# A change to a kernel

A Trainium2 kernel in raw Bass for eight cores. Each change is traced through the code before it is run; then its result is given, and at the end why.

## The inputs

From the reference program:

~~~python
D_MODEL = 2048
BATCH = 2
SEQ = 8192
DEPTH = 1
CHUNK = 64
D_MIX = D_MODEL
CONV_WIDTH = D_MIX // 2
CONV_HEADS = 8
CONV_HEAD_DIM = CONV_WIDTH // CONV_HEADS
CONV_K = 3
POOL_WIDTH = D_MIX - CONV_WIDTH
POOL_WINDOWS = (2, 4, 8, 16)
N_POOL_GROUPS = len(POOL_WINDOWS)
POOL_GROUP_DIM = POOL_WIDTH // N_POOL_GROUPS
IN_PROJ_WIDTH = 3 * CONV_WIDTH + POOL_WIDTH
D_FF = ((8 * D_MODEL // 3 + 255) // 256) * 256
EPS = 1e-6
kernel_name = "hybrid_shortconv_multiscale_pool_block"
def setup_inputs(seed: int = 0) -> dict:
    key = jax.random.key(seed)
    ks = jax.random.split(key, 16)
    L = DEPTH
    def nrm(k, shape, fan_in):
        return jax.random.normal(k, shape, jnp.float32) * (fan_in ** -0.5)
    def gain(k, shape):
        return 1.0 + 0.05 * jax.random.normal(k, shape, jnp.float32)
    return {
        "x": jax.random.normal(ks[0], (BATCH, SEQ, D_MODEL), jnp.float32),
        "ln_mix_pre": gain(ks[1], (L, D_MODEL)),
        "w_in": nrm(ks[2], (L, D_MODEL, IN_PROJ_WIDTH), D_MODEL),
        "conv_w": nrm(ks[3], (L, CONV_K, CONV_WIDTH), CONV_K),
        "pool_w": nrm(ks[4], (L, N_POOL_GROUPS, POOL_GROUP_DIM, POOL_GROUP_DIM), POOL_GROUP_DIM),
        "pool_scale": gain(ks[5], (L, POOL_WIDTH)),
        "w_out": nrm(ks[6], (L, D_MIX, D_MODEL), D_MIX),
        "ln_mix_post": gain(ks[7], (L, D_MODEL)),
        "ln_ffn_pre": gain(ks[8], (L, D_MODEL)),
        "w_gate": nrm(ks[9], (L, D_MODEL, D_FF), D_MODEL),
        "w_up": nrm(ks[10], (L, D_MODEL, D_FF), D_MODEL),
        "w_down": nrm(ks[11], (L, D_FF, D_MODEL), D_FF),
        "ln_ffn_post": gain(ks[12], (L, D_MODEL)),
    }
~~~

## The kernel

This version passes the check below. Parts that the changes do not touch are left out, as marked.

~~~python
import numpy as np
import concourse.bass as bass
import concourse.mybir as mybir
from concourse.bass_utils import run_bass_kernel_spmd
from contextlib import ExitStack
F32 = mybir.dt.float32
BF16 = mybir.dt.bfloat16
AF = mybir.ActivationFunctionType
ALU = mybir.AluOpType
N_CORES = 8
D = 2048
KC = 16
TT = 512
NTILE = 4
TOK = 2048
HALO = 16
DFF = 5632
FC = 44
EPS = 1e-6
NCONST = 160
C_G0, C_G1, C_G2, C_G3, C_CONV, C_PSC, C_INV = 0, 16, 32, 48, 64, 88, 96
STD_P = 3
class Count:
    def __init__(self, sem):
        self.sem, self.n, self.value = sem, 0, {}
    def tick(self, *events):
        self.n += 1
        for ev in events:
            self.value[ev] = self.n
        return 1
    def landed(self, *events):
        self.n += 16
        for ev in events:
            self.value[ev] = self.n
        return 16
    def at(self, *event):
        return self.value[event] if PASS["real"] else 1
    def has(self, *event):
        return event in self.value
PASS = {"real": False}
class Nothing:
    def then_inc(self, sem, n):
        return self
class Queue:
    def __init__(self, engine):
        self.engine, self.past = engine, {}
    def wait_ge(self, sem, value):
        if self.engine is None or self.past.get(sem.name, 0) >= value:
            return
        self.past[sem.name] = value
        self.engine.wait_ge(sem, value)
    def matmul(self, out, **kw):
        return self.engine.matmul(out, **kw) if self.engine is not None else Nothing()
    def activation(self, **kw):
        return self.engine.activation(**kw) if self.engine is not None else Nothing()
    def tensor_tensor(self, **kw):
        return self.engine.tensor_tensor(**kw) if self.engine is not None else Nothing()
    def tensor_scalar(self, **kw):
        return self.engine.tensor_scalar(**kw) if self.engine is not None else Nothing()
    def scalar_tensor_tensor(self, **kw):
        return self.engine.scalar_tensor_tensor(**kw) if self.engine is not None else Nothing()
    def memset(self, ap, value):
        return self.engine.memset(ap, value) if self.engine is not None else Nothing()
    def dma_start(self, **kw):
        return self.engine.dma_start(**kw) if self.engine is not None else Nothing()
class Ring:
    def __init__(self, slots):
        self.slots, self.turn, self.of, self.before, self.holder = list(slots), 0, {}, {}, {}
        self.kept = set()
    def take(self, *key, lo=0, keep=False):
        for _ in range(len(self.slots) + 1):
            if self.turn < lo:
                self.turn = lo
            s = self.slots[self.turn]
            self.turn = (self.turn + 1) % len(self.slots)
            if s not in self.kept:
                break
        else:
            raise RuntimeError("no buffer is free")
        if keep:
            self.kept.add(s)
        self.of[key], self.before[key] = s, self.holder.get(s)
        self.holder[s] = key
        return s
    def give(self, *key):
        self.kept.discard(self.of[key])
    def restart(self):
        self.turn, self.holder, self.kept = 0, {}, set()
def std_plan():
    plan, ns, nx, ng = {}, 0, 0, 0
    for m in range(1, 8 * STD_P + 1):
        st, x1, xg, closed = [], [], [], False
        if m >= 2:
            while ns < KC and 8.6 + 1.45 * ns < 1.73 * m:
                st.append(ns)
                ns += 1
                closed = ns == KC
            while nx < min(KC, ns + 4):
                x1.append(nx)
                nx += 1
            if ns == KC:
                for _ in range(3):
                    if ng < KC:
                        xg.append(ng)
                        ng += 1
        plan[m] = (st, closed, x1, xg)
    assert ns == KC
    return plan, list(range(ng, KC))
STD_PLAN, STD_REST = std_plan()
N_ACC = 3
J0 = 2
SEQ = [(par, j) for par in (0, 1) for j in range(J0)] + [(par, j) for j in range(J0, 8) for par in (0, 1)]
TAIL_PAIRS = [6, 7, 5, 0, 1, 2, 3, 4]
STEP = {pj: s for s, pj in enumerate(SEQ)}
POOLED = [s for s in range(16) if SEQ[s][1] % 2 == 1]
YP_AT = {s: s + 2 if SEQ[s][1] >= J0 or SEQ[s][0] == 1 else s + 1 for s in POOLED}
YP = {n: [s for s in POOLED if YP_AT[s] == n] for n in range(18)}
PST = {n: [s for s in POOLED if YP_AT[s] + 1 == n] for n in range(18)}
GROUPS = [(kind, f) for f in range(STD_P, 22) for kind in ("g", "u")]
NG = len(GROUPS)
CONV_OUT_AT = [3, 4, 5, 7, 8, 9, 11, 12]
N_CONV_GU = 24
STD_F = [list(range(STD_P)), list(range(STD_P - 1, -1, -1))]
HALVES = [[(f, e2) for f in STD_F[par] for e2 in range(2)] for par in range(2)]
def std_unit(p, par, f, z):
    return ("std", p, par if f == 0 else 0, f, z)
def unit_stages():
# ... lines 128 to 140 left out
    slot, before, before_sums, before_isums, turn, holder = {}, {}, [], [], [0, 1, 2, 3, 4], {}
    for st in stages:
# ... lines 143 to 151 left out
        if st[0] in ("std", "gu"):
# ... lines 153 to 158 left out
STAGES, SLOT, BEFORE, BEFORE_SUMS, BEFORE_ISUMS = unit_stages()
PLACE = {st: n for n, st in enumerate(STAGES)}
def build_program():
    nc = bass.Bass("TRN2", target_bir_lowering=False)
    xt = nc.dram_tensor("xt", [NTILE, 128, KC, TT], F32, kind="ExternalInput").ap()
    xhalo_d = nc.dram_tensor("xhalo_d", [128, KC, HALO], F32, kind="ExternalInput").ap()
    consts_d = nc.dram_tensor("consts", [128, NCONST], F32, kind="ExternalInput").ap()
    w_in_d = nc.dram_tensor("wst_in", [16, 128, 4096], F32, kind="ExternalInput").ap()
    pool_w_d = nc.dram_tensor("pool_w", [4, 256, 256], F32, kind="ExternalInput").ap()
    w_out_d = nc.dram_tensor("wst_out", [8, 128, 4096], F32, kind="ExternalInput").ap()
    w_gu_d = nc.dram_tensor("wst_gu", [44, 128, 4096], F32, kind="ExternalInput").ap()
    w_dn_d = nc.dram_tensor("wst_dn", [8, 128, 11264], F32, kind="ExternalInput").ap()
    yT = nc.dram_tensor("yT", [NTILE, 128, KC, TT], F32, kind="ExternalOutput").ap()
    wo_bf = nc.dram_tensor("wo_bf", [8, 128, 4096], BF16, kind="Internal").ap()
    wd_bf = nc.dram_tensor("wd_bf", [8, 128, 11264], BF16, kind="Internal").ap()
    rsd = nc.dram_tensor("rsd", [2, 128, TT], F32, kind="Internal").ap()
    pool_w_v = pool_w_d.rearrange("g (kc p) j -> p g kc j", p=128)
    with ExitStack() as es:
        def sb(name, shape, dt):
            return es.enter_context(nc.sbuf_tensor(name, shape, dt))
        def count(name):
            return Count(es.enter_context(nc.semaphore(name)))
        XG = sb("XG", [128, 56, TT], BF16)
        F0 = sb("F0", [128, FC, TT], BF16)
        F1 = sb("F1", [128, FC, TT], BF16)
        units = [sb(f"unit{i}", [128, 4096], BF16) for i in range(5)]
        Tt = [sb(f"tt{i}", [128, TT], F32) for i in range(10)]
# ... lines 186 to 193 left out
        banks = [es.enter_context(nc.psum_tensor(f"bank{i}", [128, TT], F32)) for i in range(8)]
        mm, ac, dv = count("mm_done"), count("act_done"), count("vec_done")
        unit_in = [count(f"unit_in{i}") for i in range(5)]
        x_in = [[count(f"x{w}_in{i}") for i in range(8)] for w in range(2)]
# ... lines 198 to 212 left out
        def ps(*key):
            return banks[bank_ring.of[key]]
        def sqv(*key):
            i = sq_ring.of.get(key, 0)
            return Tt[7 + i // 2][:].bitcast(BF16)[:, (i % 2) * TT:(i % 2 + 1) * TT]
        def sc(*key):
            return Tt[sc_ring.of.get(key, 4)]
        def gt(*key):
            return Tt[gt_ring.of.get(key, 0)]
        def cst(c):
            return consts[:, c:c + 1]
        def f32v(ap):
            return ap.bitcast(F32).rearrange("p a b -> p (a b)")
        def xg(par, k):
            return XG[:, 16 * par + k, :]
        def mixed(par, k):
            if par == 0:
                return XG[:, 32 + k, :]
            return XG[:, 48 + k, :] if k < 8 else F0[:, k - 8, :]
        def ffv(par, i):
            if par:
                lo = 2 * i if i < 4 else 2 * i + 4
                return f32v(F0[:, lo:lo + 2, :])
            if i < 12:
                return f32v(XG[:, 32 + 2 * i:34 + 2 * i, :])
            return f32v(XG[:, 2 * i:2 * i + 2, :])
        def ffv2(par, n):
            if par == 0:
                t, lo = XG, 32 + 4 * n if n < 6 else 4 * n
            else:
                t, lo = F0, 4 * n if n < 2 else 4 * n + 4
            return t[:, lo:lo + 4, :].bitcast(F32).rearrange("p (k a) b -> p k (a b)", a=2)
        def xs(k, where=0):
            return f32v(F0[:, 12 + 2 * k:14 + 2 * k, :]) if where == 0 else f32v(XG[:, 16 + 2 * k:18 + 2 * k, :])
        def xs2(n, where=0):
            t = F0[:, 12 + 4 * n:16 + 4 * n, :] if where == 0 else XG[:, 16 + 4 * n:20 + 4 * n, :]
            return t.bitcast(F32).rearrange("p (k a) b -> p k (a b)", a=2)
        def x1v(i):
            return f32v(XG[:, 2 * i:2 * i + 2, :])
        def x1v2(n):
            return XG[:, 4 * n:4 * n + 4, :].bitcast(F32).rearrange("p (k a) b -> p k (a b)", a=2)
        def nxb(i):
            return f32v((F0, F1)[i // 2][:, 40 + 2 * (i % 2):42 + 2 * (i % 2), :])
        def mov(i):
            return f32v(F1[:, 2 * i:2 * i + 2, :])
        def wide(i):
            return f32v(F1[:, 32 + 3 * i:35 + 3 * i, :])[:, 0:528]
        def vbuf(par, j):
            return f32v(F0[:, 24:27, :])[:, 0:528] if par == 1 and j >= J0 else wide(1)
        def PL(i):
            return F1[:, 12 + i, :]
        poolw = F0[:, 8:12, :].rearrange("p a b -> p (a b)").rearrange("p (g k n) -> p g k n", g=4, k=2)
        def ffa(par, f):
            return (F0, F1)[par][:, f, :]
        def unit(st):
            return units[SLOT[st]]
        def unit_at(st):
            return unit_in[SLOT[st]]
        def quad(st, n):
            return unit(st)[:, 1024 * n:1024 * n + 1024]
        def SQ(z, n):
            return units[4][:, (2 * z + n) * 1024:(2 * z + n + 1) * 1024]
        def XB(lo):
            return XG[:, lo:lo + 8, :]
        IT1, IT2, IT3 = F0[:, 36:44, :], F1[:, 20:28, :], F0[:, 28:36, :]
        def IT4(lo, hi):
            if hi <= 4:
                return F1[:, 28 + lo:28 + hi, :]
            t = Tt[lo // 2 - 2][:].bitcast(BF16).rearrange("p (k n) -> p k n", n=TT)
            return t[:, lo % 2:lo % 2 + hi - lo, :]
        def csq(i):
            t = Tt[(3, 6)[(i // 2) % 2]][:].bitcast(BF16)
            return t[:, (i % 2) * TT:(i % 2 + 1) * TT]
        def tensor_program(q):
            def bank(*key, keep=False):
                b = bank_ring.take(*key, keep=keep)
                old = bank_ring.before[key]
                if old is not None and ac.has("bank", *old):
                    q.wait_ge(ac.sem, ac.at("bank", *old))
                if old is not None and dv.has("bank", *old):
                    q.wait_ge(dv.sem, dv.at("bank", *old))
                return banks[b]
            def unit_ready(st):
                q.wait_ge(unit_at(st).sem, unit_at(st).at(*st))
            def ones_mm(out, rhs, first, end):
                return q.matmul(out, lhsT=ones[:], rhs=rhs, start=first, stop=end)
            def first_norm(t):
                b = bank("x_stat", t, keep=True)
                for kc in range(KC):
                    src = ac if kc % 2 == 0 else dv
                    q.wait_ge(src.sem, src.at("x_sq", t, kc))
                    ones_mm(b[:], sqv("x_sq", t, kc), kc == 0, kc == KC - 1).then_inc(
                        mm.sem, mm.tick(("x_stat", t, kc), ("sq", "x_sq", t, kc)))
                bank_ring.give("x_stat", t)
            def in_stage(p):
                def cols(s):
                    j = SEQ[s][1]
                    u0, u1 = ("in", p, j, 0), ("in", p, j, 1)
                    return (("C", u0, 0), ("u", u0, 1), ("v", u1, 0), ("B", u1, 1))
                def wv(st, k, col):
                    o = (2 * col + k // 8) * 1024 + (k % 8) * 128
                    return unit(st)[:, o:o + 128]
                def halos(s, keep=False):
                    b = bank("halo", s, keep=keep)
                    q.wait_ge(dv.sem, dv.at("xgh"))
                    for hi, (name, st, col) in enumerate(cols(s)[:3]):
                        unit_ready(st)
                        for k in range(KC):
                            i = q.matmul(b[:, 16 * hi:16 * hi + HALO], lhsT=wv(st, k, col), rhs=xgh[:, k, :],
                                         start=k == 0, stop=k == KC - 1)
                    i.then_inc(mm.sem, mm.tick(("halo", s)))
                def M(s, part):
                    par, j = SEQ[s]
                    if p == 0 and s == 0:
                        if part == 1:
                            return
                        bs = {c[0]: bank("in", p, s, c[0]) for c in cols(s)}
                        for two in (cols(s)[:2], cols(s)[2:]):
                            unit_ready(two[0][1])
                            for k in range(KC):
                                q.wait_ge(dv.sem, dv.at("xg", p, par, k))
                                for name, st, col in two:
                                    i = q.matmul(bs[name][:], lhsT=wv(st, k, col), rhs=xg(par, k), start=k == 0, stop=k == KC - 1)
                                    if k == KC - 1:
                                        i.then_inc(mm.sem, mm.tick(("in", p, s, name)))
                    else:
                        for name, st, col in cols(s)[2 * part:2 * part + 2]:
                            b = bank("in", p, s, name)
                            unit_ready(st)
                            for k in range(KC):
                                q.wait_ge(dv.sem, dv.at("xg", p, par, k))
                                i = q.matmul(b[:], lhsT=wv(st, k, col), rhs=xg(par, k), start=k == 0, stop=k == KC - 1)
                            done = [("in", p, s, name)]
                            if par == 1 and name == "B":
                                done += [("unit", "in", p, j, 0), ("unit", "in", p, j, 1)]
                            i.then_inc(mm.sem, mm.tick(*done))
                    if p == 0 and par == 0 and part == 0:
                        halos(s)
                def stats(s):
                    for x in PST[s]:
                        pool_stats(p, x)
                    if s >= 1:
                        head_stats(p, s - 1)
                    for x in YP[s]:
                        pool_mm(p, x)
                def plain(s, col):
                    par, j = SEQ[s]
                    name, st, c = cols(s)[col]
                    b = bank("in", p, s, name)
                    unit_ready(st)
                    for k in range(KC):
                        i = q.matmul(b[:], lhsT=wv(st, k, c), rhs=xg(par, k), start=k == 0, stop=k == KC - 1)
                    done = [("in", p, s, name)]
                    if par == 1 and name == "B":
                        done.append(("unit", "in", p, j, 1))
                        if j == 7:
                            done.append(("in_done", p, 1))
                    i.then_inc(mm.sem, mm.tick(*done))
# ... lines 371 to 395 left out
                    q.wait_ge(dv.sem, dv.at("ic22", p, j))
                    product(a, quad(st, 3), lambda k: IT4(k, k + 1)[:, 0, :], False, ("in", p, s, "u"), ("unit", "in", p, j, 0))
                    bank_ring.give("ia", p, j)
                    plain(s, 3)
                    if p == 0:
                        bank_ring.give("halo", s)
                for s in range(16):
                    if SEQ[s][1] >= J0:
                        if SEQ[s][0] == 0:
                            seven(s)
                        else:
                            plain(s, 2)
                            stats(s)
                            plain(s, 3)
                        continue
                    M(s, 0)
                    stats(s)
                    if p == 0 and s == 1:
                        first_norm(1)
                    if p == 1 and s == 0:
                        acc_stats("rs3", 0, 1)
                    M(s, 1)
            def head_stats(p, s):
                par, j = SEQ[s]
                b = bank("hst", p, s)
                q.wait_ge(ac.sem, ac.at("y_sq", p, s))
                ones_mm(b[:], sqv("y_sq", p, s), True, True).then_inc(mm.sem, mm.tick(("hst", p, s), ("sq", "y_sq", p, s)))
            def pool_mm(p, s):
                par, j = SEQ[s]
                g = j // 2
                for e2 in range(2):
                    b = bank("yp", p, s, e2)
                    q.wait_ge(dv.sem, dv.at("pl", p, par, j))
                    q.wait_ge(poolw_in.sem, poolw_in.at("poolw", p))
                    for k in range(2):
                        i = q.matmul(b[:], lhsT=poolw[:, g, k, e2 * 128:(e2 + 1) * 128], rhs=PL(4 * par + (2 * g + k) % 4),
                                     start=k == 0, stop=k == 1)
                    i.then_inc(mm.sem, mm.tick(("yp", p, s, e2)))
            def pool_stats(p, s):
                b = bank("pst", p, s)
                for e2 in range(2):
                    q.wait_ge(ac.sem, ac.at("yp_sq", p, s, e2))
                    ones_mm(b[:], sqv("yp_sq", p, s, e2), e2 == 0, e2 == 1).then_inc(
                        mm.sem, mm.tick(("pst", p, s, e2), ("sq", "yp_sq", p, s, e2)))
            def acc_stats(what, p, par):
                b = bank(what, p, par)
                q.wait_ge(dv.sem, dv.at("acc_out", what, p, par))
                ones_mm(b[:], sqv("acc_out", what, p, par), True, True).then_inc(
                    mm.sem, mm.tick((what, p, par), ("sq", "acc_out", what, p, par)))
            def chain_stat(p, par, i):
                b = bank("cst", p, par, keep=True) if i == 0 else ps("cst", p, par)
                q.wait_ge(ac.sem, ac.at("x1_sq", p, par, i))
                ones_mm(b[:], csq(i), i == 0, i == KC - 1).then_inc(mm.sem, mm.tick(("cst", p, par, i)))
                if i == KC - 1:
                    bank_ring.give("cst", p, par)
            def out_tile(p, par):
                def block(i, lo, hi):
                    st = ("out", p, par, i // 2)
                    b = bank("out", p, par, i, keep=hi < KC) if lo == 0 else ps("out", p, par, i)
                    unit_ready(st)
                    w = unit(st)[:, :].rearrange("p (k n) -> p k n", n=256)
                    for k in range(lo, hi):
                        q.wait_ge(dv.sem, dv.at("mixed", p, par, k))
                        inst = q.matmul(b[:], lhsT=w[:, k, (i % 2) * 128:(i % 2 + 1) * 128], rhs=mixed(par, k),
                                        start=k == 0, stop=k == KC - 1)
                    if hi == KC:
                        bank_ring.give("out", p, par, i)
                        inst.then_inc(mm.sem, mm.tick(("out", p, par, i), ("unit", *st)))
# ... lines 464 to 484 left out
            def std_tile(p, par):
                m = 0
                for f in STD_F[par]:
                    for e2 in range(2):
                        for z in range(2):
# ... lines 490 to 492 left out
                            for h in range(2):
# ... lines 494 to 499 left out
                                if par == 0:
# ... lines 501 to 503 left out
                                    for x in STD_PLAN[m][0]:
                                        chain_stat(p, 1, x)
            def product(b, lhs, rhs, first, *done):
                for k in range(8):
                    i = q.matmul(b[:], lhsT=lhs[:, k * 128:(k + 1) * 128], rhs=rhs(k),
                                 start=first and k == 0, stop=k == 7, skip_group_check=not first)
                i.then_inc(mm.sem, mm.tick(*done))
            def xgk(lo):
                return lambda k: XG[:, lo + k, :]
            def gu_fast(p):
                for n in range(NG + 1):
# ... lines 515 to 541 left out
                    if p == 0 and 2 <= n < 34:
                        t, kc = divmod(n - 2, KC)
                        b = bank("nx_stat", t, keep=True) if kc == 0 else ps("nx_stat", t)
                        q.wait_ge(ac.sem, ac.at("nx_sq", t, kc))
                        ones_mm(b[:], sqv("nx_sq", t, kc), kc == 0, kc == KC - 1).then_inc(
                            mm.sem, mm.tick(("nx_stat", t, kc), ("sq", "nx_sq", t, kc)))
                        if kc == KC - 1:
# ... lines 549 to 585 left out
        def scalar_program(q):
            def act(func, out, in_, *done, scale=1.0, bias=0.0):
                if func == AF.Copy:
                    return q.activation(out=out, in_=in_, func=func).then_inc(ac.sem, ac.tick(*done))
                return q.activation(out=out, in_=in_, func=func, scale=scale, bias=bias).then_inc(ac.sem, ac.tick(*done))
            def rsqrt(bank_key, n, out, *done):
                cols = out.shape[1]
                act(AF.Ln, out, ps(*bank_key)[:, 0:cols], ("bank", *bank_key), scale=1.0 / n, bias=EPS)
                q.wait_ge(ac.sem, ac.n)
                act(AF.Exp, out, out, *done, scale=-0.5)
            def sq_take(*key, lo=0):
                sq_ring.take(*key, lo=lo)
                old = sq_ring.before[key]
                if old is not None:
                    src = mm if mm.has("sq", *old) else dv
                    q.wait_ge(src.sem, src.at("sq", *old))
                return sqv(*key)
            def sc_take(*key):
                sc_ring.take(*key)
                old = sc_ring.before[key]
                if old is not None:
                    q.wait_ge(dv.sem, dv.at("sc", *old))
                return sc(*key)
            def gt_take(*key):
                gt_ring.take(*key)
                old = gt_ring.before[key]
                if old is not None:
                    q.wait_ge(dv.sem, dv.at("gt", *old))
                return gt(*key)
            def first_norm(t):
                for kc in range(KC):
                    if kc % 2 == 0:
                        out = sq_take("x_sq", t, kc)
                        q.wait_ge(x_in[0][kc // 2].sem, x_in[0][kc // 2].at("x", t, kc // 2))
                        act(AF.Square, out, xs(kc), ("x_sq", t, kc))
                    else:
                        sq_ring.take("x_sq", t, kc)
                q.wait_ge(mm.sem, mm.at("x_stat", t, KC - 1))
                rsqrt(("x_stat", t), D, Tt[t][:], ("x_rs", t))
            def heads(p, s):
                out = sc_take("head", p, s)
                q.wait_ge(mm.sem, mm.at("hst", p, s))
                rsqrt(("hst", p, s), 128, out[:], ("head", p, s))
            def pool_evac(p, s):
                for e2 in range(2):
                    q.wait_ge(mm.sem, mm.at("yp", p, s, e2))
                    if s > POOLED[0]:
                        q.wait_ge(dv.sem, dv.at("pool", p, POOLED[POOLED.index(s) - 1], e2))
                    act(AF.Copy, mov(4 + e2), ps("yp", p, s, e2)[:], ("yp", p, s, e2))
                    out = sq_take("yp_sq", p, s, e2)
                    act(AF.Square, out, ps("yp", p, s, e2)[:], ("yp_sq", p, s, e2), ("bank", "yp", p, s, e2))
            def pools(p, s):
                out = sc_take("pool", p, s)
                q.wait_ge(mm.sem, mm.at("pst", p, s, 1))
                rsqrt(("pst", p, s), 256, out[:], ("pool_rs", p, s))
            def in_stage(p):
                def folds(s):
                    par, j = SEQ[s]
                    if j >= J0 and par == 0:
                        q.wait_ge(mm.sem, mm.at("iP1", p, j))
                        q.wait_ge(dv.sem, dv.at("cu", p, s - 1))
                        act(AF.Copy, mov(0), ps("ia", p, j)[:], ("is1", p, j))
                        q.wait_ge(mm.sem, mm.at("iP5", p, j))
                        act(AF.Copy, Tt[9][:], ps("ib", p, j)[:], ("is5", p, j))
                        q.wait_ge(mm.sem, mm.at("iP6", p, j))
                        act(AF.Copy, Tt[6][:], ps("ia", p, j)[:], ("ih2", p, j))
# ... lines 652 to 675 left out
                def E1(s):
# ... lines 677 to 681 left out
                    elif s >= 1:
                        q.wait_ge(dv.sem, dv.at("pl", p, *SEQ[3 if s > 3 else s - 1]))
                    if p == 1 and s == 2 * J0 + 1:
                        q.wait_ge(y_out[5].sem, y_out[5].at("y", 0, 1, 5))
# ... lines 686 to 700 left out
                def y_square(s):
                    out = sq_take("y_sq", p, s)
                    q.wait_ge(dv.sem, dv.at("y", p, s))
                    act(AF.Square, out, mov(2 + s % 2), ("y_sq", p, s))
                if p == 1:
                    q.wait_ge(dv.sem, dv.at("xg", 1, 1, KC - 1))
                for s in range(16):
                    if p == 0 and s == 1:
# ... lines 709 to 723 left out
            def acc_rsqrt(what, p, par, out):
                q.wait_ge(mm.sem, mm.at(what, p, par))
                rsqrt((what, p, par), D, out[:], (what, p, par))
            def evac(what, p, par, i, out):
                key = (what, p, par, i)
                q.wait_ge(mm.sem, mm.at(*key))
                if i == 0:
                    act(AF.Square, Tt[2][:], ps(*key)[:], ("e_sq", *key))
                else:
                    sq = sq_take("e_sq", *key)
                    act(AF.Square, sq, ps(*key)[:], ("e_sq", *key))
                act(AF.Copy, out, ps(*key)[:], ("e", *key), ("bank", *key))
                if i == KC - 1:
                    sq_ring.take("acc_out", {"out": "rs1", "dn": "rs3"}[what], p, par)
# ... lines 738 to 752 left out
            def chain_sq(p, par, i):
                if i >= 4:
                    q.wait_ge(mm.sem, mm.at("cst", p, par, i - 4))
                q.wait_ge(dv.sem, dv.at("x1", p, par, i))
                act(AF.Square, csq(i), xs(i, par), ("x1_sq", p, par, i))
            def chain_rsqrt(p, par):
                q.wait_ge(mm.sem, mm.at("cst", p, par, KC - 1))
                rsqrt(("cst", p, par), D, Tt[1][:], ("rs2", p, par))
# ... lines 761 to 780 left out
                def silu(n):
                    f, e2 = HALVES[par][n]
                    if n >= 2:
                        f0, e0 = HALVES[par][n - 2]
                        q.wait_ge(dv.sem, dv.at("ff", p, par, 2 * f0 + e0))
                    elif par == 1:
                        q.wait_ge(dv.sem, dv.at("ff", p, 0, 4 + n))
                    q.wait_ge(mm.sem, mm.at("std", p, par, f, e2, 0))
                    act(AF.Silu, Tt[(4, 9)[n % 2]][:], ps("std", p, par, f, e2, 0)[:], ("silu", p, par, n),
                        ("bank", "std", p, par, f, e2, 0))
# ... lines 791 to 806 left out
                def fin(n, bank_key, idx):
                    if GROUPS[n][0] == "g":
                        act(AF.Silu, gt_take("gsilu", p, n, idx)[:], ps(*bank_key)[:], ("gsilu", p, n, idx), ("bank", *bank_key))
# ... lines 810 to 845 left out
            def evac_dn(p, par, i):
                if i == 0:
                    if par == 0:
                        q.wait_ge(dv.sem, dv.at("ff", p, 0, FC - 1))
                        q.wait_ge(rs_io[1].sem, rs_io[1].at("rs_out", 1))
                    else:
                        q.wait_ge(dv.sem, dv.at("acc_out", "rs3", p, 0))
                evac("dn", p, par, i, ffv(par, i))
            def dn_tile(p, par):
                for c in range(8):
                    if par == 1 and c == 0:
                        acc_rsqrt("rs3", p, 0, Tt[3])
                    if c >= 1:
                        evac_dn(p, par, 2 * c - 2)
                        evac_dn(p, par, 2 * c - 1)
                evac_dn(p, par, 14)
                evac_dn(p, par, 15)
# ... lines 863 to 877 left out
            acc_rsqrt("rs3", 1, 1, Tt[3])
        def vector_program(q):
            def tt(out, in0, in1, op, *done):
                return q.tensor_tensor(out=out, in0=in0, in1=in1, op=op).then_inc(dv.sem, dv.tick(*done))
            def stt(out, in0, scalar, in1, op1, *done):
                return q.scalar_tensor_tensor(out=out, in0=in0, scalar=scalar, in1=in1, op0=ALU.mult, op1=op1).then_inc(
                    dv.sem, dv.tick(*done))
            def own():
                q.wait_ge(dv.sem, dv.n)
            def first_norm(t):
                for kc in range(1, KC, 2):
                    old = sq_ring.before.get(("x_sq", t, kc))
                    if old is not None:
                        src = mm if mm.has("sq", *old) else ac
                        q.wait_ge(src.sem, src.at("sq", *old))
                    q.wait_ge(x_in[0][kc // 2].sem, x_in[0][kc // 2].at("x", t, kc // 2))
                    tt(sqv("x_sq", t, kc), xs(kc), xs(kc), ALU.mult, ("x_sq", t, kc))
                q.wait_ge(ac.sem, ac.at("x_rs", t))
                for kc in range(KC):
                    stt(xg(t, kc), xs(kc), cst(C_G0 + kc), Tt[t][:], ALU.mult, ("xg", 0, t, kc))
            def heads(p, s):
                par, j = SEQ[s]
                q.wait_ge(ac.sem, ac.at("head", p, s))
                q.wait_ge(dv.sem, dv.at("y", p, s))
                tt(mixed(par, j), mov(2 + s % 2), sc("head", p, s)[:], ALU.mult, ("mixed", p, par, j), ("sc", "head", p, s))
            def pools(p, s):
                par, j = SEQ[s]
                q.wait_ge(ac.sem, ac.at("pool_rs", p, s))
                for e2 in range(2):
                    c = j - 1 + e2
                    if p == 1 and par == 1 and c < 8:
                        q.wait_ge(y_out[c // 4].sem, y_out[c // 4].at("y", 0, 1, c // 4))
                    stt(mixed(par, 8 + c), mov(4 + e2), cst(C_PSC + c), sc("pool", p, s)[:], ALU.mult,
                        ("mixed", p, par, 8 + c), ("pool", p, s, e2), ("sc", "pool", p, s))
            def window_sums(p, s):
# ... lines 913 to 941 left out
            def in_stage(p):
                cu, pp = wide(0), mov(1)
                def E0(s):
# ... lines 945 to 957 left out
                    if s >= 1 and 2 * p + SEQ[s - 1][0] < NTILE - 1:
                        q.wait_ge(ac.sem, ac.at("carry_cu", 2 * p + SEQ[s - 1][0], SEQ[s - 1][1]))
                    if s >= 1:
                        q.wait_ge(dv.sem, dv.at("pp", p, s - 1))
# ... lines 962 to 966 left out
                    own()
                    q.tensor_scalar(out=pp, in0=cu[:, 2:2 + TT], scalar1=cst(C_CONV + 16 + j), scalar2=None, op0=ALU.mult).then_inc(
                        dv.sem, dv.tick(("pp0", p, s)))
                    if t > 0:
# ... lines 971 to 975 left out
                def gate(s):
                    q.wait_ge(mm.sem, mm.at("in", p, s, "B"))
                    if s >= 2:
                        q.wait_ge(ac.sem, ac.at("y_sq", p, s - 2))
                    q.wait_ge(dv.sem, dv.at("pp", p, s))
                    if s >= 2:
                        q.wait_ge(dv.sem, dv.at("mixed", p, *SEQ[s - 2]))
                    tt(mov(2 + s % 2), pp, ps("in", p, s, "B")[:], ALU.mult, ("y", p, s), ("bank", "in", p, s, "B"))
                    if SEQ[s][1] < J0:
                        window_sums(p, s)
                def sums_a(j):
                    st, z = ("in", p, j, 0), j % 2
                    q.wait_ge(unit_at(st).sem, unit_at(st).at(*st))
                    if j >= J0 + 2:
                        q.wait_ge(mm.sem, mm.at("iP6", p, j - 2))
                    tt(SQ(z, 0), quad(st, 2), quad(st, 3), ALU.add, ("iS1", p, j))
                    own()
                    tt(SQ(z, 1), SQ(z, 0), quad(st, 0), ALU.subtract, ("iS2", p, j))
# ... lines 994 to 1016 left out
                def operand_sums(s):
                    if s == J0:
                        q.wait_ge(dv.sem, dv.at("xg", p, 1, KC - 1))
                        if p == 1:
                            q.wait_ge(mm.sem, mm.at("dn", 0, 1, KC - 1))
# ... lines 1022 to 1072 left out
            def chain_scale(p, par, i):
                stt(mov(i), mov(i), cst(C_G1 + i), Tt[0][:], ALU.mult, ("ms", p, par, i))
            def chain_start(p, par):
                q.wait_ge(ac.sem, ac.at("rs1", p, par))
                q.wait_ge(ac.sem, ac.at("e", "out", p, par, 0))
                chain_scale(p, par, 0)
            def chain_x1(p, par, i):
                if i + 1 < KC:
                    q.wait_ge(ac.sem, ac.at("e", "out", p, par, i + 1))
                    chain_scale(p, par, i + 1)
                q.wait_ge(x_in[par][i // 2].sem, x_in[par][i // 2].at("x", 2 * p + par, i // 2, "r"))
                q.wait_ge(dv.sem, dv.at("ms", p, par, i))
                tt(xs(i, par), mov(i), xs(i, par), ALU.add, ("x1", p, par, i))
            def chain_xf(p, par, i):
                q.wait_ge(ac.sem, ac.at("rs2", p, par))
                if par == 1:
                    q.wait_ge(x1_out[1][i // 4].sem, x1_out[1][i // 4].at("x1", p, 1, i // 4))
                q.wait_ge(dv.sem, dv.at("x1", p, par, i))
                if par == 1 and i >= 1:
                    q.wait_ge(dv.sem, dv.at("xf", p, 1, i // 2))
                stt(xg(par, i), xs(i, par), cst(C_G2 + i), Tt[1][:], ALU.mult, ("xf", p, par, i))
# ... lines 1094 to 1113 left out
                def gated(n):
                    f, e2 = HALVES[par][n]
                    q.wait_ge(mm.sem, mm.at("std", p, par, f, e2, 1))
                    q.wait_ge(ac.sem, ac.at("silu", p, par, n))
                    tt(ffa(par, 2 * f + e2), ps("std", p, par, f, e2, 1)[:], Tt[(4, 9)[n % 2]][:], ALU.mult,
                       ("ff", p, par, 2 * f + e2), ("std_end", p, par), ("bank", "std", p, par, f, e2, 1))
# ... lines 1120 to 1146 left out
                def sums_a(n):
                    st, z = ("gu", p, n), n % 2
                    q.wait_ge(unit_at(st).sem, unit_at(st).at(*st))
                    if n >= 2:
                        q.wait_ge(mm.sem, mm.at("P6", p, n - 2))
                    tt(SQ(z, 0), quad(st, 2), quad(st, 3), ALU.add, ("S1", p, n))
                    own()
                    tt(SQ(z, 1), SQ(z, 0), quad(st, 0), ALU.subtract, ("S2", p, n))
                    tt(quad(st, 2), quad(st, 0), quad(st, 2), ALU.subtract, ("S3", p, n))
                def sums_b(n):
                    st = ("gu", p, n)
                    q.wait_ge(mm.sem, mm.at("P1", p, n))
                    q.wait_ge(dv.sem, dv.at("S3", p, n))
                    tt(quad(st, 0), quad(st, 1), SQ(n % 2, 1), ALU.subtract, ("S4", p, n))
                def fin(n, bank_key, idx, par, f):
                    if GROUPS[n][0] == "u":
                        q.wait_ge(ac.sem, ac.at("gsilu", p, n - 1, idx))
                        tt(ffa(par, f), ps(*bank_key)[:], gt("gsilu", p, n - 1, idx)[:], ALU.mult, ("ff", p, par, f),
                           ("bank", *bank_key), ("gt", "gsilu", p, n - 1, idx))
# ... lines 1166 to 1204 left out
            def tail_start(p, par):
                q.wait_ge(ac.sem, ac.at("rs3", p, par))
            def tail_scale(p, par, i):
                q.wait_ge(ac.sem, ac.at("e", "dn", p, par, i))
                stt(ffv(par, i), ffv(par, i), cst(C_G3 + i), Tt[3][:], ALU.mult, ("fs", p, par, i))
            def tail_add(i):
                q.wait_ge(dv.sem, dv.at("fs", 1, 1, i))
                q.wait_ge(x1_back[i // 2].sem, x1_back[i // 2].at("x1", i // 2))
                tt(x1v(i), ffv(1, i), x1v(i), ALU.add, ("y", i))
            def next_x(t, n, i):
                q.wait_ge(chunk_in[i].sem, chunk_in[i].at("op", t, n))
                q.wait_ge(rs_io[t].sem, rs_io[t].at("rs_in", t))
                stt(xg(t, n), Tt[i][:], cst(C_G0 + n), Tt[t][:], ALU.mult, ("xg", 1, t, n))
# ... lines 1218 to 1258 left out
        def gpsimd_program(q):
            state = {"load": 0, "conv": 0}
            def load(st):
# ... lines 1262 to 1272 left out
                    src = w_in_d[2 * st[2] + st[3]]
                elif st[0] == "out":
                    src = wo_bf[st[3]]
                    q.wait_ge(CONV_OF("wo", st[3]).sem, CONV_OF("wo", st[3]).at("wo", st[3]))
                elif st[0] == "std":
                    src = w_gu_d[2 * st[3] + st[4]]
                elif st[0] == "gu":
                    src = w_gu_d[2 * STD_P + st[2]]
                else:
                    size = 4096 if st[4] < 2 else 3072
                    src = wd_bf[st[3]][:, st[4] * 4096:st[4] * 4096 + size]
                    for i in range(4):
                        q.wait_ge(CONV_OF("wd", st[3], i).sem, CONV_OF("wd", st[3], i).at("wd", st[3], i))
                if PLACE[st] == 0:
                    q.wait_ge(x_in[0][4].sem, x_in[0][4].at("x", 0, 4))
                elif PLACE[st] < 4:
                    q.wait_ge(x_in[0][6].sem, x_in[0][6].at("x", 0, 6))
                b = 2048 if size == 4096 else 1024
                q.dma_start(out=unit(st)[:, 0:size].rearrange("p (a b) -> p a b", b=b),
                            in_=src.rearrange("p (a b) -> p a b", b=b)).then_inc(unit_in[s].sem, unit_in[s].landed(st))
            def done(*used):
                for st in used:
                    gone.add(st)
                while state["load"] < len(STAGES):
                    st = STAGES[state["load"]]
                    if BEFORE[st] is not None and BEFORE[st] not in gone:
                        return
                    load(st)
                    state["load"] += 1
            def convert(dst, src, *key):
                c = conv[state["conv"] % 4]
                conv_at[key] = state["conv"] % 4
                state["conv"] += 1
                if c.n:
                    q.wait_ge(c.sem, c.n)
                q.dma_start(out=dst, in_=src).then_inc(c.sem, c.landed(key))
            def CONV_OF(*key):
                return conv[conv_at.get(key, 0)]
            def load_pw(p):
                if p == 1:
                    q.wait_ge(mm.sem, mm.at("dn", 0, 0, KC - 1))
                q.dma_start(out=poolw, in_=pool_w_v).then_inc(poolw_in.sem, poolw_in.landed(("poolw", p)))
            def conv_out(u):
                convert(wo_bf[u].rearrange("p (a b) -> p a b", b=2048), w_out_d[u].rearrange("p (a b) -> p a b", b=2048), "wo", u)
            def conv_dn(u):
                c, i = divmod(u, 4)
                convert(wd_bf[c][:, i * 2816:(i + 1) * 2816].rearrange("p (a b) -> p a b", b=1408),
                        w_dn_d[c][:, i * 2816:(i + 1) * 2816].rearrange("p (a b) -> p a b", b=1408), "wd", c, i)
            def add_y(p, par, n):
                q.wait_ge(x1_out[par][n].sem, x1_out[par][n].at("x1", p, par, n))
                q.wait_ge(dv.sem, dv.at("fs", p, par, 2 * n + 1))
                q.dma_start(out=yT[2 * p + par][:, 2 * n:2 * n + 2, :], in_=ffv2(par, n), accum_op=ALU.add).then_inc(
                    y_out[n].sem, y_out[n].landed(("y", p, par, n)))
# ... lines 1326 to 1368 left out
        def sync_program(q):
            def load_x(t, n, where, *ev):
                c = x_in[where][n]
                q.dma_start(out=xs2(n, where), in_=xt[t][:, 2 * n:2 * n + 2, :]).then_inc(c.sem, c.landed(ev))
            def store_x1(p, par, n):
                q.wait_ge(dv.sem, dv.at("x1", p, par, 2 * n + 1))
                c = x1_out[par][n]
                q.dma_start(out=yT[2 * p + par][:, 2 * n:2 * n + 2, :], in_=xs2(n, par)).then_inc(c.sem, c.landed(("x1", p, par, n)))
            def reload_x1(n):
                q.wait_ge(x1_out[1][n].sem, x1_out[1][n].at("x1", 1, 1, n))
                c = x1_back[n]
                q.dma_start(out=x1v2(n), in_=yT[3][:, 2 * n:2 * n + 2, :]).then_inc(c.sem, c.landed(("x1", n)))
            def store_y(n):
                q.wait_ge(dv.sem, dv.at("y", 2 * n + 1))
                q.dma_start(out=yT[3][:, 2 * n:2 * n + 2, :], in_=x1v2(n)).then_inc(y_end[n].sem, y_end[n].landed(("y", n)))
            def load_chunk(t, kc, i, *ev):
                q.dma_start(out=Tt[i][:], in_=xt[t][:, kc, :]).then_inc(chunk_in[i].sem, chunk_in[i].landed(ev))
            q.dma_start(out=consts[:], in_=consts_d).then_inc(consts_in.sem, consts_in.landed(("consts",)))
            q.dma_start(out=xhalo[:], in_=xhalo_d).then_inc(halo_in.sem, halo_in.landed(("halo",)))
            for n in range(8):
                load_x(0, n, 0, "x", 0, n)
            for n in range(8):
                q.wait_ge(dv.sem, dv.at("xg", 0, 0, 2 * n + 1))
                load_x(1, n, 0, "x", 1, n)
            for p in range(2):
                if p == 0:
                    for n in range(3):
                        q.wait_ge(dv.sem, dv.at("xg", 0, 1, 2 * n + 1))
                        load_x(0, n, 0, "x", 0, n, "r")
                else:
                    for n in range(3):
                        q.wait_ge(y_out[n + 2].sem, y_out[n + 2].at("y", 0, 1, n + 2))
                        load_x(2, n, 0, "x", 2, n, "r")
                q.wait_ge(mm.sem, mm.at("in_done", p, 1))
                for n in (4, 5, 6, 7, 3):
                    if n == 3:
                        q.wait_ge(dv.sem, dv.at("pl", p, 1, 7))
                        if p == 0:
                            q.wait_ge(ac.sem, ac.at("carry_v", 1, 7))
# ... lines 1408 to 1417 left out
                if p == 0:
                    q.wait_ge(x1_out[0][7].sem, x1_out[0][7].at("x1", 0, 0, 7))
                    q.wait_ge(dv.sem, dv.at("xf", 0, 0, KC - 1))
                    for n in range(32):
                        if n >= 4:
                            q.wait_ge(ac.sem, ac.at("nx_sq", *divmod(n - 4, KC)))
                        if n == 21:
                            q.wait_ge(ac.sem, ac.at("nx_rs", 0))
                            q.dma_start(out=rsd[0], in_=Tt[7][:]).then_inc(rs_io[0].sem, rs_io[0].landed(("rs_out", 0)))
                        c = next_in[n % 4]
                        q.dma_start(out=nxb(n % 4), in_=xt[2 + n // KC][:, n % KC, :]).then_inc(
                            c.sem, c.landed(("nx", n // KC, n % KC)))
                    q.wait_ge(ac.sem, ac.at("nx_rs", 1))
                    q.dma_start(out=rsd[1], in_=Tt[7][:]).then_inc(rs_io[1].sem, rs_io[1].landed(("rs_out", 1)))
                    q.wait_ge(dv.sem, dv.at("ff", 0, 0, FC - 1))
                    for t in range(2):
                        q.wait_ge(rs_io[t].sem, rs_io[t].at("rs_out", t))
                        q.dma_start(out=Tt[t][:], in_=rsd[t]).then_inc(rs_io[t].sem, rs_io[t].landed(("rs_in", t)))
                    for n in range(KC):
                        if n >= 2:
                            q.wait_ge(dv.sem, dv.at("xg", 1, 0, n - 2))
                        load_chunk(2, n, (6, 9)[n % 2], "op", 0, n)
                if p == 1:
# ... lines 1441 to 1445 left out
                if p == 0:
                    for n in range(KC):
                        q.wait_ge(dv.sem, dv.at("xg", 1, 1, n - 4) if n >= 4 else dv.at("xg", 1, 0, KC - 1))
                        load_chunk(3, n, (4, 5, 6, 9)[n % 4], "op", 1, n)
            for n in range(N_ACC, 8):
# ... lines 1451 to 1469 left out
        def _(e):
            sync_program(Queue(e))
        @block.gpsimd
        def _(e):
            gpsimd_program(Queue(e))
        @block.tensor
        def _(e):
            tensor_program(Queue(e))
        @block.scalar
        def _(e):
            scalar_program(Queue(e))
        @block.vector
        def _(e):
            vector_program(Queue(e))
    return nc
_PROGRAM = None
def _host_layout(x, ln_mix_pre, w_in, conv_w, pool_w, pool_scale, w_out, ln_mix_post,
# ... lines 1487 to 1495 left out
    def stage_major(w, ncol):
        K, N = w.shape
        return np.ascontiguousarray(
            w.reshape(K // 128, 128, N // ncol, ncol).transpose(2, 1, 0, 3).reshape(N // ncol, 128, (K // 128) * ncol))
# ... lines 1500 to 1506 left out
    def pk(v):
        return np.asarray(v, f32).reshape(-1, 128).T
# ... lines 1509 to 1520 left out
        xt = np.ascontiguousarray(
            x[b, q * TOK:(q + 1) * TOK, :].reshape(NTILE, TT, KC, 128).transpose(0, 3, 2, 1))
# ... lines 1523 to 1525 left out
        cst = base.copy()
# ... lines 1527 to 1533 left out
def kernel(x, ln_mix_pre, w_in, conv_w, pool_w, pool_scale, w_out, ln_mix_post,
# ... lines 1535 to 1538 left out
    if _PROGRAM is None:
        _PROGRAM = build_program()
# ... lines 1541 to 1548 left out
~~~

## The check

Each version is built for the chip and then run in the instruction-level simulator with its race detector on. The run must end, and the outputs must be finite and agree with the reference within bounds. A version can fail by a data race, a semaphore race, a deadlock, NaN or inf, wrong values, a read of memory that it has not written, or a refusal by the build. The simulator fills memory that was never written with NaN and refuses most reads of bytes that still belong to an earlier tile.

## Change 1, to the kernel above

~~~diff
--- before.py
+++ after.py
@@ -109,7 +109,7 @@
 STD_PLAN, STD_REST = std_plan()
 N_ACC = 3
 J0 = 2
-SEQ = [(par, j) for par in (0, 1) for j in range(J0)] + [(par, j) for j in range(J0, 8) for par in (0, 1)]
+SEQ = [(par, j) for j in range(8) for par in (0, 1)]
 TAIL_PAIRS = [6, 7, 5, 0, 1, 2, 3, 4]
 STEP = {pj: s for s, pj in enumerate(SEQ)}
 POOLED = [s for s in range(16) if SEQ[s][1] % 2 == 1]
@@ -247,6 +247,12 @@
         def xs2(n, where=0):
             t = F0[:, 12 + 4 * n:16 + 4 * n, :] if where == 0 else XG[:, 16 + 4 * n:20 + 4 * n, :]
             return t.bitcast(F32).rearrange("p (k a) b -> p k (a b)", a=2)
+        def xo(n, blocks):
+            lo = 2 * n
+            t = XG[:, 36 + lo:36 + lo + 2 * blocks, :] if n < 10 else F1[:, lo:lo + 2 * blocks, :]
+            return t.bitcast(F32).rearrange("p (k a) b -> p k (a b)", a=2)
+        def x0(t, k):
+            return xs(k) if t == 0 else xo(k, 1)[:, 0, :]
         def x1v(i):
             return f32v(XG[:, 2 * i:2 * i + 2, :])
         def x1v2(n):
@@ -351,7 +357,7 @@
                 def stats(s):
                     for x in PST[s]:
                         pool_stats(p, x)
-                    if s >= 1:
+                    if s >= 1 and (p, s) != (0, 1):
                         head_stats(p, s - 1)
                     for x in YP[s]:
                         pool_mm(p, x)
@@ -408,10 +414,11 @@
                             stats(s)
                             plain(s, 3)
                         continue
+                    if p == 0 and s == 1:
+                        head_stats(p, 0)
+                        first_norm(1)
                     M(s, 0)
                     stats(s)
-                    if p == 0 and s == 1:
-                        first_norm(1)
                     if p == 1 and s == 0:
                         acc_stats("rs3", 0, 1)
                     M(s, 1)
@@ -616,8 +623,8 @@
                 for kc in range(KC):
                     if kc % 2 == 0:
                         out = sq_take("x_sq", t, kc)
-                        q.wait_ge(x_in[0][kc // 2].sem, x_in[0][kc // 2].at("x", t, kc // 2))
-                        act(AF.Square, out, xs(kc), ("x_sq", t, kc))
+                        q.wait_ge(x_in[t][kc // 2].sem, x_in[t][kc // 2].at("x", t, kc // 2))
+                        act(AF.Square, out, x0(t, kc), ("x_sq", t, kc))
                     else:
                         sq_ring.take("x_sq", t, kc)
                 q.wait_ge(mm.sem, mm.at("x_stat", t, KC - 1))
@@ -890,11 +897,11 @@
                     if old is not None:
                         src = mm if mm.has("sq", *old) else ac
                         q.wait_ge(src.sem, src.at("sq", *old))
-                    q.wait_ge(x_in[0][kc // 2].sem, x_in[0][kc // 2].at("x", t, kc // 2))
-                    tt(sqv("x_sq", t, kc), xs(kc), xs(kc), ALU.mult, ("x_sq", t, kc))
+                    q.wait_ge(x_in[t][kc // 2].sem, x_in[t][kc // 2].at("x", t, kc // 2))
+                    tt(sqv("x_sq", t, kc), x0(t, kc), x0(t, kc), ALU.mult, ("x_sq", t, kc))
                 q.wait_ge(ac.sem, ac.at("x_rs", t))
                 for kc in range(KC):
-                    stt(xg(t, kc), xs(kc), cst(C_G0 + kc), Tt[t][:], ALU.mult, ("xg", 0, t, kc))
+                    stt(xg(t, kc), x0(t, kc), cst(C_G0 + kc), Tt[t][:], ALU.mult, ("xg", 0, t, kc))
             def heads(p, s):
                 par, j = SEQ[s]
                 q.wait_ge(ac.sem, ac.at("head", p, s))
@@ -1285,8 +1292,10 @@
                         q.wait_ge(CONV_OF("wd", st[3], i).sem, CONV_OF("wd", st[3], i).at("wd", st[3], i))
                 if PLACE[st] == 0:
                     q.wait_ge(x_in[0][4].sem, x_in[0][4].at("x", 0, 4))
+                elif PLACE[st] == 1:
+                    q.wait_ge(x_in[0][6].sem, x_in[0][6].at("x", 0, 6))
                 elif PLACE[st] < 4:
-                    q.wait_ge(x_in[0][6].sem, x_in[0][6].at("x", 0, 6))
+                    q.wait_ge(x_in[1][5].sem, x_in[1][5].at("x", 1, 5))
                 b = 2048 if size == 4096 else 1024
                 q.dma_start(out=unit(st)[:, 0:size].rearrange("p (a b) -> p a b", b=b),
                             in_=src.rearrange("p (a b) -> p a b", b=b)).then_inc(unit_in[s].sem, unit_in[s].landed(st))
@@ -1387,9 +1396,11 @@
             q.dma_start(out=xhalo[:], in_=xhalo_d).then_inc(halo_in.sem, halo_in.landed(("halo",)))
             for n in range(8):
                 load_x(0, n, 0, "x", 0, n)
+            first = ("in", 0, 0, 0)
+            q.wait_ge(unit_at(first).sem, unit_at(first).at(*first))
             for n in range(8):
-                q.wait_ge(dv.sem, dv.at("xg", 0, 0, 2 * n + 1))
-                load_x(1, n, 0, "x", 1, n)
+                q.dma_start(out=xo(2 * n, 2), in_=xt[1][:, 2 * n:2 * n + 2, :]).then_inc(
+                    x_in[1][n].sem, x_in[1][n].landed(("x", 1, n)))
             for p in range(2):
                 if p == 0:
                     for n in range(3):
~~~

### Trace

1. The diff, hunk by hunk.
 - `SEQ`: alternates parity for every j. It feeds `STEP`, `POOLED`, `YP_AT`, `YP` and `PST`.
 - `xo`, `x0`: new views for tile 1's x in XG and F1.
 - `stats`: skips `head_stats` at (p, s) = (0, 1).
 - Tensor loop: at p=0, s=1, `head_stats(p, 0)` and `first_norm(1)` move ahead of `M(1, 0)`.
 - Scalar and vector `first_norm`: read `x0(t, kc)` and wait on `x_in[t]`.
 - `load`: PLACE 1 waits on `x_in[0][6]`; PLACE 2 and 3 wait on `x_in[1][5]`.
 - Sync: waits for the first weight unit, then loads tile 1 into `xo` with no `xg` waits.

2. `SEQ`. Old: (0,0),(0,1),(1,0),(1,1),(0,2),(1,2)... New: (0,0),(1,0),(0,1),(1,1),(0,2),(1,2)... Only s=1 and s=2 trade places, and from s=3 on nothing moves. `SEQ[3 if s > 3 else s - 1]` in E1 therefore still names (1,1) for late steps, and for s=1,2,3 the step just before. Steps s=0..3 all use `wide(1)`, since `vbuf` needs `j >= J0` for F0, so waiting on the previous `pl` is the right wait.

3. Pool schedule. `POOLED` becomes [2,3,6,7,...]. s=2 is (0,1): `YP_AT` 3, `PST` 4. s=3 is (1,1): 5 and 6. A middle one, s=6, gives 8 and 9. `pool_mm` at 3 needs `pl` of s=2, issued by `gate(2)`; `stats(3)` also demands y_sq of s=2 from the same gate, so this asks for nothing later. `PST[4]` now falls in an even step served by `seven`, whose body is left out. The old table already had `PST[6] = [3]` on an even step, so that path carried such work, and `pool_evac` uses `POOLED[0]`, which follows the list.

4. Shapes of `xo`. n=0: XG 36:38; n=8 with two blocks: XG 52:56; n=10: F1 20:24; n=14: F1 28:32. XG has 56 planes and F1 has 44. Four bf16 planes of 512 bitcast to [4, 256] F32 and regroup to [2, 512], matching `xt[1][:, 2n:2n+2, :]`. `x0(1, 15)` is F1 30:32, inside the last DMA. Every byte read has a writer under the same index.

5. Does another owner touch XG 36..55 or F1 20..31 while tile 1 is there? `mixed(0,k)` reaches XG 36 at k=4, and `mixed(0,8+c)` starts at XG 40, first for s=2. `mixed(1,0)` is XG 48, first for s=1. `heads` waits for `y` of its step, which needs `in` matmuls with every `xg(0,1,k)`; those values are written by the stt reads of tile 1. Scalar's squares precede `x_stat`, `x_rs` and so every `xg`. IT2 (F1 20:28) and IT4 (F1 28:32) are filled by `operand_sums`, which at s == J0 = 2 waits `dv.at("xg", p, 1, KC - 1)`. PL is F1 12..19, `wide` F1 32..43, `mov(0..5)` F1 0..11: disjoint. The overwrites follow the reads.

6. The old region. `load_x(0, n, 0, "x", 0, n, "r")` writes F0 12..23 after `xg(0,1,2n+1)`. That vector instruction comes after all `xg(0,0)` ones on the same counter, and scalar's tile 0 squares precede `x_rs(0)`. Tile 0 has been fully read.

7. Semaphores. `x_in[0][n]`: tile 0 gives 16, "r" now gives 32. `x_in[1][n]`: tile 1 gives 16, a later "r" 32. Can a wait for 16 be met by the wrong DMA? Each semaphore has one DMA in flight: the next needs `xg(0,1)` or `in_done`, both downstream of the first landing. The skill on DMA warns against two in flight on one semaphore; that does not arise. The gpsimd wait on `x_in[1][5]` precedes the loads of `in 0,1`, which `in_done` needs. The sync wait on the first unit sees 16; that slot refills only after `("unit","in",0,0,...)` is released by par 1's B, which needs tile 1, hence sync past the wait.

8. A start-up cycle? Sync issues tile 0 before waiting. PLACE 0 waits for `x_in[0][4]`, already issued; PLACE 1 for `x_in[0][6]`, likewise. Sync then passes and issues all eight of tile 1; PLACE 2 proceeds at `x_in[1][5]`. No back edge is visible.

9. Tensor at s=1. M(0,0) makes all four outputs and the halo. Then `head_stats(0)` waits y_sq(0,0), which needs only `gate(0)`. `first_norm(1)` takes a bank and gives it back before `M(1,0)`, whose `xg(0,1,k)` waits need it. Does scalar or vector ask for `in` of s=1 before its own `first_norm(1)`? Scalar's loop opens with `if p == 0 and s == 1:`, but that body and vector's loop are left out. In the old order too, `head_stats(0)` preceded `first_norm(1)`, so y_sq(0) already came ahead of the end of scalar's norm. Whether something wanting C or u of s=1 comes first is not printed. This is the one residual hang risk.

10. Banks, taking ring order 0..7 as an assumption, with `halo_stat` in 0: x_stat 0 in 1, s=0 in 2..5, halo 6, hst 7, x_stat 1 in 0, then s=1 in 1..4. The wait on each old holder is on `halo_stat`, x_stat 0 or s=0 work, already possible. `head_stats(0)` is issued once, because `stats(1)` skips it at p=0.

11. Carries. (1,0) now follows (0,0) directly. `E0` waits `carry_cu` of `SEQ[s - 1]` before s, so the (0,0) carry was already due before E0(1); consecutive parities were also the rule for j >= 2. In p=1, `M` waits `dv.at("xg", p, par, k)` for every k, so the swapped s=1 has its operand.

12. Rotating buffers. `mov(2 + s % 2)` is guarded by `y_sq` and `mixed` of s-2, and `gate` uses SEQ for that. Units of j=0 free at s=1, those of j=1 at s=3: earlier or equal. IT4's Tt[1] share is written only after step 5's wait, hence after x_rs(1) was used.

13. Weighing. No printed line gives a race, a stale read or a changed value. The riskiest new access is tile 1's x in F1 20..31 and XG 36..55; `operand_sums`' wait on `xg(p,1,KC-1)` and the matmul dependence of `mixed` close it. What remains is a possible deadlock from unseen scalar or vector order at s=1. The forecast is a pass.

Verdict before the run: it passes the check (chance of passing: 79 in 100).

### Result

The version passed the check. It also gave the right result on a Trainium2 chip.

## Why change 1 passed

A near version failed with a semaphore race:

~~~text
SemaphoreRace: SP (I-62) increments semaphore 113:x0_in5 from 16 to 32 and is not ordered after Activation (I-13640)'s wait for it >= 16, which can be met by SP (I-53) (incremented it to 16) and also by this update: on hardware the wait may pass after either.
~~~

From that version to this one:

~~~diff
--- before.py
+++ after.py
@@ -358,5 +358,5 @@
                     for x in PST[s]:
                         pool_stats(p, x)
-                    if s >= 1:
+                    if s >= 1 and (p, s) != (0, 1):
                         head_stats(p, s - 1)
                     for x in YP[s]:
@@ -416,4 +416,5 @@
                         continue
                     if p == 0 and s == 1:
+                        head_stats(p, 0)
                         first_norm(1)
                     M(s, 0)
@@ -623,5 +624,5 @@
                     if kc % 2 == 0:
                         out = sq_take("x_sq", t, kc)
-                        q.wait_ge(x_in[0][kc // 2].sem, x_in[0][kc // 2].at("x", t, kc // 2))
+                        q.wait_ge(x_in[t][kc // 2].sem, x_in[t][kc // 2].at("x", t, kc // 2))
                         act(AF.Square, out, x0(t, kc), ("x_sq", t, kc))
                     else:
@@ -897,5 +898,5 @@
                         src = mm if mm.has("sq", *old) else ac
                         q.wait_ge(src.sem, src.at("sq", *old))
-                    q.wait_ge(x_in[0][kc // 2].sem, x_in[0][kc // 2].at("x", t, kc // 2))
+                    q.wait_ge(x_in[t][kc // 2].sem, x_in[t][kc // 2].at("x", t, kc // 2))
                     tt(sqv("x_sq", t, kc), x0(t, kc), x0(t, kc), ALU.mult, ("x_sq", t, kc))
                 q.wait_ge(ac.sem, ac.at("x_rs", t))
@@ -1295,5 +1296,5 @@
                     q.wait_ge(x_in[0][6].sem, x_in[0][6].at("x", 0, 6))
                 elif PLACE[st] < 4:
-                    q.wait_ge(x_in[0][5].sem, x_in[0][5].at("x", 1, 5))
+                    q.wait_ge(x_in[1][5].sem, x_in[1][5].at("x", 1, 5))
                 b = 2048 if size == 4096 else 1024
                 q.dma_start(out=unit(st)[:, 0:size].rearrange("p (a b) -> p a b", b=b),
@@ -1400,5 +1401,5 @@
             for n in range(8):
                 q.dma_start(out=xo(2 * n, 2), in_=xt[1][:, 2 * n:2 * n + 2, :]).then_inc(
-                    x_in[0][n].sem, x_in[0][n].landed(("x", 1, n)))
+                    x_in[1][n].sem, x_in[1][n].landed(("x", 1, n)))
             for p in range(2):
                 if p == 0:
~~~

The easiest break is the removed `q.wait_ge(dv.sem, dv.at("xg", 0, 0, 2 * n + 1))`. In the kernel before the change it held tile 1's load until tile 0's chunk was consumed. The new wait, `q.wait_ge(unit_at(first).sem, ...)`, orders nothing behind Activation's tile 0 waits.

The near version made the same early loads but counted them on `x_in[0][n]`. The message shows it on `x0_in5`: SP I-53 raises it to 16 and SP I-62 from 16 to 32, unordered after Activation I-13640's wait for 16. That wait is likely `first_norm(0)` at kc = 10. The deciding rule is the message's: a wait must not be satisfiable by an increment that it did not count and that is ordered neither after the wait nor after the increments it counted. The DMA skill page gives the reason: with two DMAs in flight on one semaphore, the second's early engine counts can fill the first's total.

Here `x_in[1][n].landed(("x", 1, n))` counts tile 1 apart, and the waits with `x_in[t]` follow it. For n below 3 the next rise of `x_in[0][n]` waits for `dv.at("xg", 0, 1, 2 * n + 1)`; for the others the sync loop first waits for `in_done`. Both follow tile 0's reads.

The bytes hold too: `xo` lies in XG 36 to 55 and F1 20 to 31. `operand_sums` waits for `xg(p, 1, KC - 1)`, and `mixed` depends on matmuls over all of `xg(0, 1, k)`.

The trace in hindsight. The forecast was right. Step 7 decided it: it separated tile 0's and tile 1's counts and asked whether a wait for 16 could be met by the wrong DMA, which is exactly the near version's fault. Step 5 closed the reuse of bytes. Step 3 leaned on the unprinted body of `seven`, step 9 on left-out scalar and vector loops, and step 10 on an assumed ring order. Step 7 took the later loads on `x_in[1][n]` and the stage at PLACE 2 from lines not printed. The pass settles step 9's doubt about a start-up deadlock; the chip run gave the right result.

To carry over. When a change moves a DMA ahead of the wait that held it back, check for every semaphore it increments whether an earlier wait on that semaphore may still be pending while the increments it counts may not yet have arrived; separate data buffers do not replace a separate count.
